# A change to a kernel

A Trainium2 kernel in Tile. Each change is traced through the code before it is run; then its result is given, and at the end why.

## The inputs

From the reference program:

~~~python
D_MODEL = 2048
BATCH = 1
SEQ = 256
DEPTH = 2
DEC_BATCH = 1
DEC_SEQ = 64
PAST_LEN = 256
CHUNK = 64
N_EVEN = (DEPTH + 1) // 2
N_ODD = DEPTH // 2
EPS = 1e-6
SSM_HEAD_DIM = 64
SSM_INNER = D_MODEL
SSM_HEADS = SSM_INNER // SSM_HEAD_DIM
SSM_GROUPS = 4
SSM_STATE = 128
SSM_CONV = 4
SSM_CONV_DIM = SSM_INNER + 2 * SSM_GROUPS * SSM_STATE
ATT_HEAD_DIM = 64
ATT_INNER = D_MODEL
ATT_HEADS = ATT_INNER // ATT_HEAD_DIM
ATT_KV_HEADS = 8
ATT_GROUP = ATT_HEADS // ATT_KV_HEADS
KV_DIM = ATT_KV_HEADS * ATT_HEAD_DIM
WINDOW = 128
CONV_WIDTH = 2 * D_MODEL
SHORT_CONV = 3
EVEN_PROJ = 2 * SSM_INNER + 2 * SSM_GROUPS * SSM_STATE + SSM_HEADS + 2 * ATT_INNER + 2 * KV_DIM
EVEN_MIX = SSM_INNER + ATT_INNER
kernel_name = "hybrid_ssd_swa_shortconv_stream_step"
_drawn_inputs = setup_inputs
def setup_inputs(seed: int = 0) -> dict:
    key = jax.random.key(seed)
    ks = jax.random.split(key, 32)
    def nrm(k, shape, s=1.0):
        return s * jax.random.normal(k, shape, jnp.float32)
    D = D_MODEL
    dt0 = jnp.exp(jax.random.uniform(ks[13], (N_EVEN, SSM_HEADS), jnp.float32, math.log(1e-3), math.log(1e-1)))
    return {
        'x_prompt': nrm(ks[0], (BATCH, SEQ, D)),
        'x_sample': nrm(ks[1], (DEC_BATCH, DEC_SEQ, D)),
        'c_prompt': nrm(ks[2], (BATCH, D)),
        'c_sample': nrm(ks[3], (DEC_BATCH, D)),
        'cache_k': nrm(ks[4], (N_EVEN, DEC_BATCH, WINDOW, ATT_KV_HEADS, ATT_HEAD_DIM)),
        'cache_v': nrm(ks[5], (N_EVEN, DEC_BATCH, WINDOW, ATT_KV_HEADS, ATT_HEAD_DIM)),
        'state_conv_a': nrm(ks[6], (N_EVEN, DEC_BATCH, SSM_CONV - 1, SSM_CONV_DIM)),
        'state_ssm': nrm(ks[7], (N_EVEN, DEC_BATCH, SSM_HEADS, SSM_HEAD_DIM, SSM_STATE), 0.1),
        'state_conv_c': nrm(ks[8], (N_ODD, DEC_BATCH, SHORT_CONV - 1, CONV_WIDTH)),
        'w_ada': nrm(ks[9], (DEPTH, D, 3 * D), D ** -0.5),
        'b_ada': nrm(ks[10], (DEPTH, 3 * D), 0.01),
        'norm_pre': 1.0 + nrm(ks[11], (DEPTH, D), 0.1),
        'norm_post': 1.0 + nrm(ks[12], (DEPTH, D), 0.1),
        'w_in_even': nrm(ks[14], (N_EVEN, D, EVEN_PROJ), D ** -0.5),
        'conv_a_w': nrm(ks[15], (N_EVEN, SSM_CONV, SSM_CONV_DIM), SSM_CONV ** -0.5),
        'conv_a_b': nrm(ks[16], (N_EVEN, SSM_CONV_DIM), 0.1),
        'dt_bias': dt0 + jnp.log(-jnp.expm1(-dt0)),
        'a_log': jnp.log(jax.random.uniform(ks[17], (N_EVEN, SSM_HEADS), jnp.float32, 1.0, 16.0)),
        'd_skip': 1.0 + nrm(ks[18], (N_EVEN, SSM_HEADS), 0.1),
        'norm_ssm': 1.0 + nrm(ks[19], (N_EVEN, SSM_INNER), 0.1),
        'sinks': nrm(ks[20], (N_EVEN, ATT_HEADS)),
        'w_out_even': nrm(ks[21], (N_EVEN, EVEN_MIX, D), EVEN_MIX ** -0.5),
        'w_in_odd': nrm(ks[22], (N_ODD, D, 4 * CONV_WIDTH), D ** -0.5),
        'conv_c_w': nrm(ks[23], (N_ODD, SHORT_CONV, CONV_WIDTH), SHORT_CONV ** -0.5),
        'w_out_odd': nrm(ks[24], (N_ODD, CONV_WIDTH, D), CONV_WIDTH ** -0.5),
    }
def setup_inputs(seed=0):
    import zlib
    import numpy as np
    out = dict(_drawn_inputs(seed))
    spreads = {}
    factors = {'sinks': 8.0}
    for name, (base, spread) in spreads.items():
        noise = np.random.default_rng([zlib.crc32(name.encode()), seed]).standard_normal(out[name].shape)
        drawn = base * np.exp(spread * noise) if base else spread * noise
        out[name] = __import__('jax').numpy.asarray(drawn.astype(out[name].dtype))
    for name, factor in factors.items():
        out[name] = (out[name] * factor).astype(out[name].dtype)
    return out
~~~

## The kernel

This version passes the check below. Parts that the changes do not touch are left out, as marked.

~~~python
from contextlib import ExitStack
import concourse.bass as bass
import concourse.tile as tile
from concourse import mybir
from concourse.masks import make_identity
from concourse._compat import with_exitstack
F32 = mybir.dt.float32
F32R = mybir.dt.float32r
I32 = mybir.dt.int32
AF = mybir.ActivationFunctionType
ALU = mybir.AluOpType
AX = mybir.AxisListType
PSUM = bass.MemoryType.PSUM
D = 2048
KT = D // 128
TP, TS = 256, 64
T = TP + TS
NH = 32
NEG = -1.0e30
EPS = 1e-6
LOOK = 2
SPE = 18
AHEAD = 3
RATE_0, RATE_A, RATE_B, RATE_C, RATE_D = 0.24, 0.55, 0.2, 0.6, 0.14
SEGS = ((0, 0, TP), (1, TP, T))
@with_exitstack
def hybrid_stream_step(ctx: ExitStack, tc: tile.TileContext, i, o):
    nc = tc.nc
    V, S, G, PE = nc.vector, nc.scalar, nc.gpsimd, nc.tensor
    const = ctx.enter_context(tc.tile_pool(name="const", bufs=1))
    wp = ctx.enter_context(tc.tile_pool(name="wp", bufs=3))
    act = ctx.enter_context(tc.tile_pool(name="act", bufs=21))
    psm = ctx.enter_context(tc.tile_pool(name="psm", bufs=3, space=PSUM))
    pss = ctx.enter_context(tc.tile_pool(name="pss", bufs=4, space=PSUM))
    psa = ctx.enter_context(tc.tile_pool(name="psa", bufs=1, space=PSUM))
    dram = ctx.enter_context(tc.tile_pool(name="dram", bufs=1, space=bass.MemoryType.DRAM))
    wk = ctx.enter_context(tc.tile_pool(name="wk", bufs=2))
    ev = ExitStack()
    sp = [ev.enter_context(tc.tile_pool(name="spe", bufs=SPE)), 512]
    def gtile(name, dt=F32):
        return act.tile([128, 4, T], dt, tag="G", name=name)
    def stile(shape, name):
        t = sp[0].tile([128, sp[1]], F32, tag="S", name=name)
        n = 1
        for d in shape[1:]:
            n *= d
        t = t[:, 0:n]
        if len(shape) == 3:
            t = t.rearrange("p (a b) -> p a b", a=shape[1])
        return t[0 : shape[0]]
    def mmps(name):
        return psm.tile([128, T], F32, tag="mm", name=name)
    def sps(shape, name):
        return pss.tile(shape, F32, tag="sm", name=name)
    def load(name, ap, pool=None, eng=None):
        t = (pool or const).tile(list(ap.shape), F32, name=name)
        (eng or nc.sync).dma_start(t, ap)
        return t
    cT = load("cT", i["cT"])
    xin = [gtile(f"x{g}") for g in range(4)]
    for g in range(4):
        nc.sync.dma_start(xin[g], i["xT"][:, 4 * g : 4 * g + 4, :])
    w0 = [act.tile([128, 4, 256], F32, tag="G", name=f"w0_{n}") for n in range(8)]
    for n in range(4):
        nc.sync.dma_start(w0[n], i["wada0"][n])
    early = [wp.tile([128, 16, 128], F32, tag="w", name=f"early{n}") for n in range(2)]
# ... lines 67 to 74 left out
    ident = const.tile([128, 128], F32, name="ident")
    make_identity(nc, ident)
    ones = const.tile([128, 128], F32, name="ones")
    V.memset(ones, 1.0)
    tri = const.tile([128, 128], F32, name="tri")
    G.affine_select(tri, ones, pattern=[[1, 128]], base=0, channel_multiplier=-1, compare_op=ALU.is_ge, fill=0.0)
    cs = const.tile([128, KT, 32], F32, name="cs")
    V.memset(cs, 0.0)
    S.activation(cs[:, :, 0:2], cT, AF.Silu)
    es = const.tile([128, 2, 32], F32, name="es")
    V.memset(es, 0.0)
    for s in range(2):
        V.memset(es[:, s, s : s + 1], 1.0)
    jobs, tasks, wait = [], [], [0]
    side = {"gen": None, "rate": 0.0, "due": 0.0}
    def tick():
        if side["gen"]:
            side["due"] += side["rate"]
            while side["due"] >= 1.0:
                side["due"] -= 1.0
                if next(side["gen"], None) is None:
                    side["gen"] = None
                    break
        if tasks:
            wait[0] -= 1
            if wait[0] <= 0:
                step()
    def step():
        w = next(tasks[0], None)
        if w is None:
            tasks.pop(0)
            w = 1
        wait[0] = w
    def run():
        for _ in jobs.pop(0)():
            tick()
    def flush():
        while jobs:
            run()
    def finish_tasks():
        while tasks:
            step()
    def finish_side():
        while side["gen"] and next(side["gen"], None) is not None:
            pass
        side["gen"] = None
    def split(dst_h, dst_l, src):
        S.activation(dst_h, src, AF.Copy)
        V.tensor_tensor(dst_l, src, dst_h.bitcast(F32), op=ALU.subtract)
    def block(src, name, entries, h, pool=wp):
        if early:
            w = early.pop(0)
        else:
            w = pool.tile([128, 16 if pool is wp else 8, 128], F32, tag="w" if pool is wp else "G", name=name)
            nc.sync.dma_start(w[:, 0 : len(entries), :], src)
        for hf in range(len(entries) // 8):
            wh = wp.tile([128, 8, 128], F32R, tag="wh", name=f"{name}h{hf}")
            wl = wp.tile([128, 8, 128], F32R, tag="wl", name=f"{name}l{hf}")
            split(wh, wl, w[:, 8 * hf : 8 * hf + 8, :])
            def mm(wh=wh, wl=wl, part=entries[8 * hf : 8 * hf + 8]):
                for n, (get, kt, st, en, then) in enumerate(part):
                    ps = get()
                    xh, xl = h[0][kt // 4][:, kt % 4, :], h[1][kt // 4][:, kt % 4, :]
                    PE.matmul(ps, lhsT=wh[:, n, :], rhs=xh, start=st, stop=False)
                    PE.matmul(ps, lhsT=wh[:, n, :], rhs=xl, start=False, stop=False)
                    PE.matmul(ps, lhsT=wl[:, n, :], rhs=xh, start=False, stop=en)
                    if then:
                        then(ps)
                    if n % 4 == 3:
                        yield
            jobs.append(mm)
            while len(jobs) > LOOK:
                run()
    def once(name, make=mmps):
        got = []
        def get():
            if not got:
                got.append(make(name))
            return got[0]
        return get
    def unit(src, name, h, then):
        get = once("p" + name)
        block(src, "w" + name, [(get, k, k == 0, k == 15, then if k == 15 else None) for k in range(16)], h)
    def pair(src, name, h, k0, then):
        en = []
        for n in range(2):
            get = once(f"p{name}{n}")
            en += [(get, k0 + k, k == 0, k == 7, then[n] if k == 7 else None) for k in range(8)]
        block(src, "w" + name, en, h)
    mod = [const.tile([128, 3, KT, 2], F32, name=f"mod{l}") for l in range(2)]
    ada_ps = {}
    def ada_pe(l, b, sub, make=None, end=True, raw=None):
        if sub == 0:
            ada_ps[b] = make(f"adap{b}")[:, 0:128] if make else psa.tile([128, 128], F32, tag="ada", name=f"adap{l}_{b}")
        ps = ada_ps[b]
        w = raw
        if raw is None:
            w = wp.tile([128, 4, 512], F32, tag="w", name=f"adaw{l}_{b}_{sub}")
            nc.sync.dma_start(w, i["wada"][l, b, sub])
        for k in range(4):
            kt = 4 * sub + k
            for q in range(4):
                PE.matmul(ps[32 * q : 32 * q + 32, :], lhsT=cs[:, kt, :],
                          rhs=(w[k] if raw else w[:, k, :])[:, 128 * q : 128 * q + 128],
                          start=kt == 0, stop=kt == 15)
        if sub == 3 and end:
            ada_end(l, b, ps)
    def ada_side(blocks):
        kts = [(l, b, kt) for l, b in blocks for kt in range(16)]
        raw = {}
        def fetch(n):
            if n < len(kts):
                l, b, kt = kts[n]
                raw[n] = stile([128, 512], f"adas{l}_{b}_{kt}")
                nc.sync.dma_start(raw[n], i["wada"][l, b, kt // 4, :, kt % 4, :])
        for n in range(AHEAD):
            fetch(n)
        yield 1
        acc = None
        for n, (l, b, kt) in enumerate(kts):
            fetch(n + AHEAD)
            w = raw.pop(n)
            if kt == 0:
                acc = [stile([128, 512], f"adac{l}_{b}_{s}") for s in range(2)]
            for s in range(2):
                c = cs[:, kt, s : s + 1]
                if kt == 0:
                    V.tensor_scalar(acc[s], w, c, None, op0=ALU.mult)
                else:
                    V.scalar_tensor_tensor(acc[s], w, c, acc[s], op0=ALU.mult, op1=ALU.add)
            if kt == 15:
                ps = psa.tile([128, 128], F32, tag="ada", name=f"adap{l}_{b}")
                for s in range(2):
                    for q in range(4):
                        PE.matmul(ps[32 * q : 32 * q + 32, :], lhsT=es[:, s, :],
                                  rhs=acc[s][:, 128 * q : 128 * q + 128], start=s == 0, stop=s == 1)
                ada_end(l, b, ps)
            yield 1
    def ada_end(l, b, ps, one=None):
        row = wk.tile([128, 128], F32, tag="arow", name=f"adar{l}_{b}_{one}")
        nr = 128 if one is None else 64
        S.activation(row[0:nr], ps[0:nr], AF.Copy)
        pt = sps([128, 128], f"adat{l}_{b}_{one}")
        PE.transpose(pt[:, 0:nr], row[0:nr], ident[0:nr, 0:nr])
        got = pt.rearrange("p (q s) -> p q s", q=4)[:, :, 0:2]
        if one is not None:
            for m in range(2):
                V.tensor_scalar(mod[0][:, m, one, :], got[:, m, :], bada[:, 0, m, one : one + 1],
                                gpre[:, 0, one : one + 1] if m else 1.0, op0=ALU.add, op1=ALU.mult)
        elif b < 8:
            dst = mod[l][:, 0:2, 2 * b : 2 * b + 2, :]
            bia = bada[:, l, 0:2, 2 * b : 2 * b + 2]
            V.tensor_tensor(dst, got.rearrange("p (m t) s -> p m t s", m=2),
                            bia.unsqueeze(3).to_broadcast([128, 2, 2, 2]), op=ALU.add)
            V.tensor_tensor(dst[:, 1], dst[:, 1],
                            gpre[:, l, 2 * b : 2 * b + 2].unsqueeze(2).to_broadcast([128, 2, 2]),
                            op=ALU.mult)
        else:
            t0 = 4 * (b - 8)
            dst = mod[l][:, 2, t0 : t0 + 4, :]
            V.tensor_tensor(dst, got, bada[:, l, 2, t0 : t0 + 4].unsqueeze(2).to_broadcast([128, 4, 2]),
                            op=ALU.add)
            V.tensor_tensor(dst, dst, gpost[:, l, t0 : t0 + 4].unsqueeze(2).to_broadcast([128, 4, 2]),
                            op=ALU.mult)
    TB = ((0, 0, 128), (128, 0, 128), (192, 64, 64))
    def rstd(ps, n, name, table=False):
        v = wk.tile([128, 3], F32, tag="rv", name=name + "v")
        vh = wk.tile([128, 3], F32, tag="rh", name=name + "h")
        y = wk.tile([128, 3], F32, tag="ry", name=name + "y")
        t = wk.tile([128, 3], F32, tag="rt", name=name + "t")
        V.tensor_scalar(v, ps, 1.0 / n, EPS, op0=ALU.mult, op1=ALU.add)
        V.tensor_scalar(vh, ps, -0.5 / n, -0.5 * EPS, op0=ALU.mult, op1=ALU.add)
        if table:
            S.activation(t, v, AF.Sqrt)
            V.reciprocal(y, t)
        else:
            V.tensor_scalar(t.bitcast(I32), v.bitcast(I32), 1, None, op0=ALU.logical_shift_right)
            V.tensor_scalar(y.bitcast(I32), t.bitcast(I32), -1.0, float(0x5F3759DF), op0=ALU.mult, op1=ALU.add)
        for _ in range(1 if table else 3):
            V.tensor_tensor(t, y, y, op=ALU.mult)
            V.tensor_tensor(t, t, vh, op=ALU.mult)
            V.scalar_tensor_tensor(y, t, 1.5, y, op0=ALU.add, op1=ALU.mult)
        dg = wk.tile([128, 3, 128], F32, tag="dg", name=name + "d", bufs=1)
        pb = sps([128, T], name + "b")
        for b, (t0, c0, n_) in enumerate(TB):
            V.tensor_scalar(dg[:, b, :], ident, y[:, b : b + 1], None, op0=ALU.mult)
            PE.matmul(pb[:, t0 + c0 : t0 + c0 + n_], lhsT=ones, rhs=dg[:, b, c0 : c0 + n_], start=True, stop=True)
        return pb
    def by_token(acc, name, one):
        ps = sps([128, 3], name)
        for b, (t0, _, _) in enumerate(TB):
            PE.matmul(ps[:, b : b + 1], lhsT=acc[:, t0 : t0 + 128], rhs=one, start=True, stop=True)
        return ps
    def sumsq(acc, t, first, name):
        sq = stile([128, T], name)
        S.activation(sq, t, AF.Square)
        if first:
            V.tensor_copy(acc, sq)
        else:
            V.tensor_tensor(acc, acc, sq, op=ALU.add)
    def modulate(xt, rs, l, k0, nk, h):
        for kt in range(k0, k0 + nk):
            g, k = kt // 4, kt % 4
            if k == 0:
                h[0].append(gtile(f"hh{l}_{g}", F32R))
                h[1].append(gtile(f"hl{l}_{g}", F32R))
            t = stile([128, T], f"mt{l}_{kt}")
            for s, a, b in SEGS:
                sc, sh = mod[l][:, 1, kt, s : s + 1], mod[l][:, 0, kt, s : s + 1]
                hi = h[0][g][:, k, a:b]
                V.scalar_tensor_tensor(t[:, a:b], xt[g][:, k, a:b], sc, rs[:, a:b], op0=ALU.mult, op1=ALU.mult)
                S.activation(hi, t[:, a:b], AF.Identity, bias=sh)
                V.scalar_tensor_tensor(h[1][g][:, k, a:b], t[:, a:b], sh, hi.bitcast(F32),
                                       op0=ALU.add, op1=ALU.subtract)
    first = [(0, b, sub) for b in range(8) for sub in range(4)]
    sums = [stile([128, T], f"ss{n}") for n in range(2)]
    for k in range(KT):
        sumsq(sums[k % 2], xin[k // 4][:, k % 4, :], k < 2, f"ss0_{k}")
    acc0 = sums[0]
    V.tensor_tensor(acc0, acc0, sums[1], op=ALU.add)
    rsb = stile([128, T], "rsb")
    S.activation(rsb, rstd(by_token(acc0, "ss0t", ones[:, 0:1]), D, "r0"), AF.Copy)
    del first[0:4]
    del first[-4:]
    def ada_first(t):
        ps = psa.tile([128, 128], F32, tag="ada", name=f"adaf{t}")
        for kt in range(16):
            for q in range(2):
                PE.matmul(ps[32 * q : 32 * q + 32, :], lhsT=cs[:, kt, :],
                          rhs=w0[4 * t + kt // 4][:, kt % 4, 128 * q : 128 * q + 128], start=kt == 0, stop=kt == 15)
        ada_end(0, 0, ps, t)
    ada_first(0)
    ep = ev.enter_context(tc.tile_pool(name="ep", bufs=1))
    kT = [stile([128, 448], f"kT{p}") for p in range(4)]
    vt = [stile([128 if n < 3 else 64, 512], f"vt{n}") for n in range(4)]
    for p in range(4):
        G.dma_start(kT[p][:, 256:384], i["cachekT"][:, p, :])
    G.dma_start(vt[2], i["cachev"])
    sinks = load("sinks", i["sinksT"], ep, G)
    cw = load("cw", i["convaw"], ep, G)
    cb = load("cb", i["convab"], ep, G)
    dskip = load("dskip", i["dskipT"], ep, G)
    nssm = load("nssm", i["normssm"], ep, G)
    dtb = load("dtb", i["dtb"], ep, G)
    cprev = load("cprev", i["cprev"], ep, G)
    alog = ep.tile([128, NH], F32, name="alog")
    G.dma_start(alog, i["alog"].to_broadcast([128, NH]))
    nca = ep.tile([128, 24, 2, 3], F32, name="nca")
    h0 = ([], [])
    acc = [gtile(f"acc{g}") for g in range(2)]
    qps = {p: act.tile([128, 5, 4, 64], F32, tag="G", name=f"q{p}") for p in range(2)}
    gps = {p: gtile(f"g{p}") for p in range(2)}
    PIECES = ((0, 1), (1, 1), (2, 2), (4, 4), (8, 4), (12, 4))
    def start_unit(n, ps, j):
        g, u = n // 4, n % 4
        if g < 2:
            a = dst = acc[g][:, u, :]
        elif g % 2 == 0:
            a = dst = qps[g // 2 - 1][:, :, u, :]
            ps = ps.rearrange("p (c t) -> p c t", c=5)
        else:
            a = dst = gps[g // 2 - 1][:, u, :]
        if j == 0:
            S.activation(a, ps, AF.Copy)
            return
        end = j == len(PIECES) - 1
        if end and g == 0:
            for s0, s1, d0 in ((0, 256, 0), (256, 320, 384)):
                V.tensor_tensor(kT[u][:, d0 : d0 + s1 - s0], ps[:, s0:s1], a[:, s0:s1], op=ALU.add)
            G.dma_start(o["nk"][:, u, 0, :], kT[u][:, 128:256])
            G.dma_start(o["nk"][:, u, 1, :], kT[u][:, 320:448])
            return
        if end and g == 1:
            dst = stile([128, T], f"vT{u}")
        V.tensor_tensor(dst, ps, a, op=ALU.add)
        if end and g == 1:
            for m, t0, nt in ((0, 0, 128), (1, 128, 128), (3, 256, 64)):
                pt = sps([128, 128], f"vp{u}_{m}")
                PE.transpose(pt[0:nt, :], dst[:, t0 : t0 + nt], ident)
                S.activation(vt[m][:, 128 * u : 128 * u + 128], pt[0:nt, :], AF.Copy)
    modulate(xin, rsb, 0, 0, 1, h0)
    for j, (k0, nk) in enumerate(PIECES):
        nxt = PIECES[j + 1] if j + 1 < len(PIECES) else None
        left = [2 * nxt[1] if nxt and j else 0]
        aside = j == len(PIECES) - 2
        if aside:
            left[0] -= 4
        if j == 1:
            side["gen"], side["rate"] = ada_side([(0, 7)]), RATE_0
        total = left[0]
        def then(n, ps, j=j, left=left, total=total, nxt=nxt):
            start_unit(n, ps, j)
            if j == 0 and n == 8:
                ada_first(1)
                modulate(xin, rsb, 0, 1, 1, h0)
            while left[0] and (total - left[0]) < total * (n + 1) / 19:
                ada_pe(*first.pop(0))
                left[0] -= 1
                if not left[0] and not aside:
                    modulate(xin, rsb, 0, *nxt, h0)
            if aside and n == 17:
                finish_side()
                modulate(xin, rsb, 0, *nxt, h0)
        src = i["ws1"][k0] if nk == 1 else i["ws2"] if nk == 2 else i["ws4"][k0 // 4 - 1]
        nu = 8 if nk == 1 else 16 // nk
        for g in range(24 // nu):
            en = []
            for u in range(nu):
                n = nu * g + u
                get = once(f"s{j}_{n}")
                en += [(get, k0 + k, k == 0, k == nk - 1,
                        (lambda ps, n=n, f=then: f(n, ps)) if k == nk - 1 else None) for k in range(nk)]
            block(src[g], f"ws{j}{g}", en, h0, act if j < 2 else wp)
    side["gen"] = ada_side([(0, b) for b in range(8, 12)] + [(1, b) for b in range(5)])
    later = [(1, b, sub) for b in range(5, 8) for sub in range(4)]
    side["rate"] = RATE_A
    CH = (
        (0, 0, 64, 0, ((0, 64),)),
        (64, 0, 128, 0, ((0, 128),)),
        (128, 0, 192, 0, ((0, 128), (1, 64))),
        (192, 64, 192, 64, ((0, 128), (1, 128))),
        (256, 256, 192, 0, ((2, 128), (3, 64))),
    )
    yah, yal = [None] * 4, [None] * 4
    def attention(p):
        qp, gp = qps.pop(p), gps.pop(p)
        S.activation(gp, gp, AF.Silu)
        ya = gtile(f"ya{p}")
        sk = sinks[:, p, :]
        prs = {}
        def scores(c):
            q0, k0, nk, c0, vb = CH[c]
            nm = f"{p}_{c}"
            ss = [sps([128, 2, 256], f"s{nm}{h}") for h in range(2)]
            for u in range(2):
                for h in range(2):
                    PE.matmul(ss[h][:, u, 0:nk], lhsT=qp[64 * h : 64 * h + 64, c, 2 * u : 2 * u + 2, :],
                              rhs=kT[p][64 * h : 64 * h + 64, k0 : k0 + nk], start=True, stop=True)
            mx = wk.tile([128, 4], F32, tag="mx", bufs=4, name=f"mx{nm}")
            for h in range(2):
                V.tensor_reduce(mx[:, 2 * h : 2 * h + 2], ss[h][:, :, 0:nk], axis=AX.X, op=ALU.max)
            V.scalar_tensor_tensor(mx, mx, 0.125, sk, op0=ALU.mult, op1=ALU.max)
            V.tensor_scalar(mx, mx, -1.0, None, op0=ALU.mult)
            pe = wk.tile([128, 4], F32, tag="es", bufs=4, name=f"es{nm}")
            V.tensor_tensor(pe, sk, mx, op=ALU.add)
            pr = [stile([128, 2, 256], f"pr{nm}{h}") for h in range(2)]
            sm = wk.tile([128, 4], F32, tag="sum", bufs=4, name=f"sum{nm}")
            for u in range(4):
                S.activation(pr[u // 2][:, u % 2, c0 : c0 + nk], ss[u // 2][:, u % 2, 0:nk], AF.Exp,
                             bias=mx[:, u : u + 1], scale=0.125, accum_out=sm[:, u : u + 1])
            S.activation(pe, pe, AF.Exp)
# ... lines 426 to 430 left out
            for h in range(2):
                V.tensor_tensor(pr[h][:, :, c0 : c0 + nk], pr[h][:, :, c0 : c0 + nk],
                                sm[:, 2 * h : 2 * h + 2].unsqueeze(2).to_broadcast([128, 2, nk]), op=ALU.mult)
            prs[c] = pr
        def turn(c):
            pr = prs.pop(c)
            pts = []
            for n, (_, kk) in enumerate(CH[c][4]):
                pp = sps([128, 4, 128], f"pt{p}_{c}{n}")
                for u in range(4):
                    PE.transpose(pp[0:kk, u, :], pr[u // 2][:, u % 2, 128 * n : 128 * n + kk], ident)
                pt = stile([128, 4, 128], f"pts{p}_{c}{n}")
                (S.activation(pt[0:kk], pp[0:kk], AF.Copy) if n == 0 else V.tensor_copy(pt[0:kk], pp[0:kk]))
                pts.append(pt)
            prs[c] = pts
        def values(c):
            pts, q0, vb = prs.pop(c), CH[c][0], CH[c][4]
            po = sps([128, 4, 64], f"o{p}_{c}")
            for n, (b, kk) in enumerate(vb):
                for h in range(2):
                    d0 = 128 * p + 64 * h
                    PE.matmul(po[64 * h : 64 * h + 64], lhsT=vt[b][0:kk, d0 : d0 + 64],
                              rhs=pts[n][0:kk, 2 * h : 2 * h + 2, :], start=n == 0, stop=n == len(vb) - 1)
            V.tensor_tensor(ya[:, :, q0 : q0 + 64], po, gp[:, :, q0 : q0 + 64], op=ALU.mult)
        for n in range(7):
            if n < 5:
                scores(n)
            yield 1
            if n >= 2:
                values(n - 2)
            yield 1
            if 1 <= n < 6:
                turn(n - 1)
            yield 1
        yah[p], yal[p] = gtile(f"yah{p}", F32R), gtile(f"yal{p}", F32R)
        split(yah[p], yal[p], ya)
    wie = i["wie"]
    flush()
    G.dma_start(o["nv"][0], vt[1])
    G.dma_start(o["nv"][1, 0:64], vt[2][64:128, :])
    G.dma_start(o["nv"][1, 64:128], vt[3])
    tasks += [attention(0), attention(1)]
    for p in range(2, 4):
        qps[p] = act.tile([128, 5, 4, 64], F32, tag="G", name=f"q{p}")
        gps[p] = gtile(f"g{p}")
        for r in range(8):
            def then(ps, p=p, r=r):
                if r < 4:
                    S.activation(qps[p][:, :, r, :], ps.rearrange("p (c t) -> p c t", c=5), AF.Copy)
                else:
                    S.activation(gps[p][:, r - 4, :], ps, AF.Copy)
                if r == 7:
                    tasks.append(attention(p))
            unit(wie[8 * p - 16 + r], f"q{p}{r}", h0, then)
    BL = ((0, 128), (128, 128), (256, 64))
    acs_b = dram.tile([3, NH, 128], F32, name="acs_b")
    acs_t = dram.tile([NH, T], F32, name="acs_t")
    dt = ep.tile([128, 3, NH], F32, name="dt")
    acum = ep.tile([128, 3, NH], F32, name="acum")
    te = ep.tile([128, 3, NH], F32, name="te")
    dec = ep.tile([128, 3, NH], F32, name="dec")
    def steps(ps):
        dtr = stile([32, T], "dtr")
        V.tensor_scalar(dtr, ps[0:32, :], dtb[:, 0:1], None, op0=ALU.add)
        tasks.append(time_steps(dtr))
    def time_steps(dtr):
        yield 1
        pd = sps([128, 3, NH], "dtp")
        V.memset(dt, 0.0)
        for b, (t0, nt) in enumerate(BL):
            PE.transpose(pd[0:nt, b, :], dtr[:, t0 : t0 + nt], ident[0:32, 0:32])
            V.tensor_copy(dt[0:nt, b, :], pd[0:nt, b, :])
        yield 1
        e_ = stile([128, 3, NH], "spe")
        s_ = stile([128, 3, NH], "sps")
        q_ = stile([128, 3, NH], "spq")
        S.activation(e_, dt, AF.Abs)
        S.activation(e_, e_, AF.Exp, scale=-1.0)
        V.tensor_scalar(s_, e_, 2.0, None, op0=ALU.add)
        V.reciprocal(s_, s_)
        V.tensor_tensor(s_, s_, e_, op=ALU.mult)
        V.tensor_tensor(q_, s_, s_, op=ALU.mult)
        V.tensor_scalar(e_, q_, 2.0 / 17, 2.0 / 15, op0=ALU.mult, op1=ALU.add)
        for n in (13, 11, 9, 7, 5, 3, 1):
            V.tensor_tensor(e_, e_, q_, op=ALU.mult)
            V.tensor_scalar(e_, e_, 2.0 / n, None, op0=ALU.add)
        V.tensor_tensor(e_, e_, s_, op=ALU.mult)
        V.scalar_tensor_tensor(dt, dt, 0.0, e_, op0=ALU.max, op1=ALU.add)
        ealog = stile([128, NH], "ealog")
        S.activation(ealog, alog, AF.Exp)
        dta = stile([128, 3, NH], "dta")
        V.scalar_tensor_tensor(dta, dt, -1.0, ealog.unsqueeze(1).to_broadcast([128, 3, NH]),
                               op0=ALU.mult, op1=ALU.mult)
        V.memset(dta[64:128, 2, :], 0.0)
        yield 5
        acp = sps([128, 2, 3, NH], "acp")
        PE.matmul(acp[:, 0], lhsT=tri, rhs=dta, start=True, stop=True)
        PE.matmul(acp[:, 1], lhsT=ones, rhs=dta, start=True, stop=True)
        V.tensor_copy(acum, acp[:, 0])
        V.tensor_tensor(te, acp[:, 1], acum, op=ALU.subtract)
        S.activation(te, te, AF.Exp)
        S.activation(dec, acp[:, 1], AF.Exp)
        V.tensor_scalar(acum, acum, -1.0, None, op0=ALU.mult)
        atp = sps([32, T], "atp")
        for b, (t0, nt) in enumerate(BL):
            PE.matmul(atp[:, t0 : t0 + nt], lhsT=dta[0:nt, b, :], rhs=tri[0:nt, 0:nt], start=True, stop=True)
        at = stile([32, T], "acumT")
        V.tensor_copy(at, atp)
        G.dma_start(acs_t, at)
        for b, (t0, nt) in enumerate(BL):
            G.dma_start(acs_b[b, :, 0:nt], at[:, t0 : t0 + nt])
    unit(wie[16], "dt", h0, steps)
    bTs, cTs, xss, zs = {}, {}, {}, {}
    def conv(ci, dst):
        def then(ps):
            xp = stile([128, 326], f"xp{ci}")
            G.memset(xp[:, 0:3], 0.0)
            G.tensor_copy(xp[:, 259:262], cprev[:, ci, :])
            S.activation(xp[:, 3:259], ps[:, 0:256], AF.Copy)
            S.activation(xp[:, 262:326], ps[:, 256:320], AF.Copy)
            G.tensor_copy(nca[:, ci, 0, :], xp[:, 256:259])
            G.tensor_copy(nca[:, ci, 1, :], xp[:, 323:326])
            cv = stile([128, 323], f"cv{ci}")
            S.activation(cv, xp[:, 0:323], AF.Identity, scale=cw[:, ci, 0:1], bias=cb[:, ci : ci + 1])
            for n in range(1, 3):
                V.scalar_tensor_tensor(cv, xp[:, n : n + 323], cw[:, ci, n : n + 1], cv, op0=ALU.mult, op1=ALU.add)
            for d0, c0, n in ((0, 0, 256), (256, 259, 64)):
                V.scalar_tensor_tensor(dst[:, d0 : d0 + n], xp[:, c0 + 3 : c0 + 3 + n], cw[:, ci, 3:4],
                                       cv[:, c0 : c0 + n], op0=ALU.mult, op1=ALU.add)
        return then
    ysh, ysl = [None] * 4, [None] * 4
    def ssd(g):
        bT, cT_, xs, z = bTs.pop(g), cTs.pop(g), xss.pop(g), zs.pop(g)
        hs = slice(8 * g, 8 * g + 8)
        sgs, xds, xws, bts, hst = {}, {}, {}, {}, [None]
        y = gtile(f"y{g}")
        def fetch(b):
            t0, nt = BL[b]
            sgs[b] = [stile([128, 4, 128], f"sg{g}_{b}{n}")[0:nt, :, 0:nt] for n in range(2)]
            for n in range(2):
                sg = sgs[b][n]
                h0_ = 8 * g + 4 * n
                G.dma_start(sg, acs_b[b : b + 1, h0_ : h0_ + 4, 0:nt].to_broadcast([nt, 4, nt]))
                G.affine_select(sg, sg, pattern=[[0, 4], [1, nt]], base=0, channel_multiplier=-1,
                                compare_op=ALU.is_ge, fill=NEG)
        def decay(b):
            nt = BL[b][1]
            for n in range(2):
                for h in range(4):
                    hd = 8 * g + 4 * n + h
                    S.activation(sgs[b][n][:, h, :], sgs[b][n][:, h, :], AF.Exp, bias=acum[0:nt, b, hd : hd + 1])
        def inputs(b):
            t0, nt = BL[b]
            nm = f"{g}_{b}"
            bc = [nt, 8, 64]
            px = sps([128, 8, 64], "px" + nm)
            for n in range(4):
                PE.transpose(px[0:nt, 2 * n : 2 * n + 2, :], xs[:, n, t0 : t0 + nt], ident)
            xds[b] = stile([128, 8, 64], "xd" + nm)[0:nt]
            V.tensor_tensor(xds[b], px[0:nt], dt[0:nt, b, hs].unsqueeze(2).to_broadcast(bc), op=ALU.mult)
            xws[b] = stile([128, 8, 64], "xw" + nm)[0:nt]
            V.tensor_tensor(xws[b], xds[b], te[0:nt, b, hs].unsqueeze(2).to_broadcast(bc), op=ALU.mult)
            pb = sps([128, 128], "pb" + nm)
            PE.transpose(pb[0:nt], bT[:, t0 : t0 + nt], ident)
            bts[b] = wk.tile([128, 128], F32, tag="bt", name="bt" + nm)
            S.activation(bts[b][0:nt], pb[0:nt], AF.Copy)
        def mix(b):
            t0, nt = BL[b]
            pcb = sps([128, 128], f"cb{g}_{b}")
            PE.matmul(pcb[0:nt, 0:nt], lhsT=bT[:, t0 : t0 + nt], rhs=cT_[:, t0 : t0 + nt], start=True, stop=True)
            for sg in sgs[b]:
                V.tensor_tensor(sg, sg, pcb[0:nt, 0:nt].unsqueeze(1).to_broadcast([nt, 4, nt]), op=ALU.mult)
        def outputs(b):
            t0, nt = BL[b]
            xd, sg = xds.pop(b), sgs.pop(b)
            yc = y[:, :, t0 : t0 + nt]
            if b == 2:
                hst[0] = stile([128, 8, 64], f"hs{g}")
                G.dma_start(hst[0], i["ssmT"][:, hs, :])
            if b:
                po = sps([128, 4, 128], f"yo{g}_{b}")[:, :, 0:nt]
                for n in range(4):
                    PE.matmul(po[:, n, :], lhsT=hst[0][:, 2 * n : 2 * n + 2, :], rhs=cT_[:, t0 : t0 + nt],
                              start=True, stop=True)
                for n in range(2):
                    V.tensor_tensor(yc[:, 2 * n : 2 * n + 2], po[:, 2 * n : 2 * n + 2],
                                    ea[n][:, :, t0 - 128 : t0 - 128 + nt], op=ALU.mult)
            pd = sps([128, 4, 128], f"yd{g}_{b}")[:, :, 0:nt]
            for h in range(8):
                PE.matmul(pd[64 * (h % 2) : 64 * (h % 2) + 64, h // 2, :], lhsT=xd[:, h, :],
                          rhs=sg[h // 4][:, h % 4, :], start=True, stop=True)
            if b:
                V.tensor_tensor(yc, yc, pd, op=ALU.add)
            else:
                S.activation(yc, pd, AF.Copy)
        def states(b):
            nt = BL[b][1]
            pst = sps([128, 8, 64], f"st{g}_{b}")
            PE.matmul(pst, lhsT=bts.pop(b)[0:nt, :], rhs=xws.pop(b), start=True, stop=True)
            hn = stile([128, 8, 64], f"h{g}_{b}")
            if b:
                V.tensor_tensor(hn, hst[0], dec[:, b, hs].unsqueeze(2).to_broadcast([128, 8, 64]), op=ALU.mult)
                V.tensor_tensor(hn, hn, pst, op=ALU.add)
                G.dma_start(o["nssm"][:, b - 1, hs, :], hn)
            else:
                S.activation(hn, pst, AF.Copy)
            hst[0] = hn
        fetch(0)
# ... lines 639 to 701 left out
    def group_z(g):
        zs[g] = gtile(f"z{g}")
        for n in range(4):
            unit(wie[17 + 10 * g + n], f"z{g}{n}", h0,
                 lambda ps, g=g, n=n: S.activation(zs[g][:, n, :], ps, AF.Copy))
    def group_xbc(g):
        bTs[g], cTs[g], xss[g] = stile([128, T], f"bT{g}"), stile([128, T], f"cT{g}"), gtile(f"xs{g}")
        for n in range(6):
            f = conv(16 + g, bTs[g]) if n == 0 else conv(20 + g, cTs[g]) if n == 1 else conv(4 * g + n - 2, xss[g][:, n - 2, :])
            def then(ps, f=f, n=n):
                f(ps)
                if n == 5:
                    tasks.append(ssd(g))
            unit(wie[21 + 10 * g + n], f"x{g}{n}", h0, then)
    group_z(0)
    ya = (yah, yal)
    for n in range(KT):
        def then(ps, n=n):
            if n % 4 == 0:
                ot[n // 4] = gtile(f"o{n // 4}")
            S.activation(ot[n // 4][:, n % 4, :], ps, AF.Copy)
# ... lines 723 to 730 left out
    facc = wk.tile([128, T], F32, tag="facc", name="facc0", bufs=1)
    def close(n, l, ps):
        t = ot[n // 4][:, n % 4, :]
        V.tensor_tensor(t, ps, t, op=ALU.add)
        sumsq(facc, t, n == 0, f"fq{l}{n}")
        if n == KT - 3:
            S.activation(wk.tile([128, 1], F32, tag="rt", name=f"table{l}"), facc[:, 0:1], AF.Sqrt)
        for s, a, b in SEGS:
            S.activation(t[:, a:b], t[:, a:b], AF.Identity, scale=mod[l][:, 2, n, s : s + 1])
    def add(n, ps):
        t = ot[n // 4][:, n % 4, :]
        V.tensor_tensor(t, ps, t, op=ALU.add)
# ... lines 743 to 759 left out
    od = ctx.enter_context(tc.tile_pool(name="od", bufs=1))
    sp[:] = ctx.enter_context(tc.tile_pool(name="spo", bufs=11)), 512
    x1 = [od.tile([128, 4, T], F32, name=f"x1_{g}") for g in range(4)]
    ccw = load("ccw", i["convcw"], od, G)
    cprevc = load("cprevc", i["cprevc"], od, G)
    ncc = od.tile([128, 32, 2, 2], F32, name="ncc")
# ... lines 766 to 768 left out
        def start(ns):
            for n in ns:
                PE.matmul(pa[n], lhsT=ident, rhs=xs[n // 4][:, n % 4, :], start=True, stop=False)
        start(pe[0:2])
        sums = by_token(facc, f"rp{l}t", ones[:, 0:1])
# ... lines 774 to 817 left out
    def wc_block(j):
        en = []
        for n in range(4):
            en += [(p4[n], 4 * j + k, j == 0 and k == 0, j == 3 and k == 3,
                    (lambda ps, n=n: channels(0, n, ps)) if j == 3 and k == 3 else None) for k in range(4)]
        block(i["wc"][j], f"wc{j}", en, h1)
    pq = mmps("x1s")
    def square(n, t):
        sq = stile([128, T], f"x1q{n}")
        S.activation(sq, t, AF.Square)
        PE.matmul(pq, lhsT=ones, rhs=sq, start=n == 0, stop=n == KT - 1)
    def more(n=1):
        for _ in range(n):
            if later:
                ada_pe(*later.pop(0), make=mmps, end=False)
# ... lines 833 to 837 left out
    sums = by_token(row, "r1t", ones[0:1, 0:1])
# ... lines 839 to 846 left out
    for c in range(32):
        if c % 4 == 0:
            def fresh(c=c):
                for m in range(2):
                    yo[m][c // 4 % 4] = gtile(f"y{m}{c}", F32R)
                return iter(())
# ... lines 853 to 860 left out
        if c == 15:
            for n in range(KT):
                def then(ps, n=n):
                    if n % 4 == 0:
                        ot[n // 4] = gtile(f"oo{n // 4}")
                    S.activation(ot[n // 4][:, n % 4, :], ps, AF.Copy)
                unit(i["woo"][n, 0], f"od{n}", yo, then)
    facc = wk.tile([128, T], F32, tag="facc", name="facc1", bufs=1)
# ... lines 869 to 873 left out
    def store(n, t):
        if n >= 12:
            nc.sync.dma_start(o["y"][:, n : n + 1, :], x1[3][:, n - 12 : n - 11, :])
        elif n % 2:
            nc.sync.dma_start(o["y"][:, n - 1 : n + 1, :], x1[n // 4][:, n % 4 - 1 : n % 4 + 1, :])
    residual(1, x1, store, [PE, G, V, G] * 3 + [PE, G, G, V])
def _layout(a):
# ... lines 881 to 883 left out
    def units(w, cols):
        k = w.shape[0] // 128
        return c(w.reshape(k, 128, w.shape[1])[:, :, cols].transpose(2, 1, 0, 3))
    def byfeat(v, *shape):
        return c(v.reshape(*shape, -1, 128).transpose(len(shape) + 1, *range(len(shape) + 1)))
    r = {}
# ... lines 890 to 896 left out
    r["wada"] = c(w[:, :, :, :, tiles, :].transpose(0, 4, 1, 3, 2, 5, 6)).reshape(2, 12, 4, 128, 4, 512)
# ... lines 898 to 917 left out
    wi = np.concatenate([a["w_in_even"][0], np.zeros((D, 1), np.float32)], 1)
    def pieces(w, nk):
        n = 16 // nk
        return w.reshape(-1, n, 128, n, nk, 128).transpose(3, 0, 2, 1, 4, 5).reshape(n, -1, 128, 16, 128)
# ... lines 922 to 951 left out
_OUTS = {
# ... lines 953 to 959 left out
def kernel(**inputs):
# ... lines 961 to 965 left out
    ins = {n: nc.dram_tensor(f"in_{n}", a.shape, F32, kind="ExternalInput").ap() for n, a in arrays.items()}
    outs = {n: nc.dram_tensor(f"out_{n}", s, F32, kind="ExternalOutput").ap() for n, s in _OUTS.items()}
# ... lines 968 to 973 left out
    nk = r["nk"].transpose(2, 3, 1, 0).reshape(2, 1, 1, 128, 8, 64)
    nv = r["nv"].reshape(2, 1, 1, 128, 8, 64)
    nca = r["nca"].transpose(2, 3, 1, 0).reshape(2, 1, 1, 3, 3072)
    nssm = r["nssm"].transpose(1, 2, 3, 0).reshape(2, 1, 1, 32, 64, 128)
    ncc = r["ncc"].transpose(2, 3, 1, 0).reshape(2, 1, 1, 2, 4096)
    first, second = ([c(v[s]) for v in (nk, nv, nca, nssm, ncc)] for s in range(2))
    return (c(y[None, :TP]), c(y[None, TP:]), *first, *second)
~~~

## The check

Each version is built for the chip and then run in the instruction-level simulator with its race detector on. The run must end, and the outputs must be finite and agree with the reference within bounds. A version can fail by a data race, a semaphore race, a deadlock, NaN or inf, wrong values, a read of memory that it has not written, or a refusal by the build. The simulator fills memory that was never written with NaN and refuses most reads of bytes that still belong to an earlier tile. Tile gives a tile its slot at its first write; tiles of one tag take their slots in the order in which the code first writes them, while other ready work may be reordered; a deadlock over slots is found when the kernel is built.

## Change 1, to the kernel above

~~~diff
--- before.py
+++ after.py
@@ -237,13 +237,16 @@
             V.tensor_tensor(dst, dst, gpost[:, l, t0 : t0 + 4].unsqueeze(2).to_broadcast([128, 4, 2]),
                             op=ALU.mult)
     TB = ((0, 0, 128), (128, 0, 128), (192, 64, 64))
-    def rstd(ps, n, name, table=False):
+    def rstd(ps, n, name, table=False, base=None):
         v = wk.tile([128, 3], F32, tag="rv", name=name + "v")
         vh = wk.tile([128, 3], F32, tag="rh", name=name + "h")
         y = wk.tile([128, 3], F32, tag="ry", name=name + "y")
         t = wk.tile([128, 3], F32, tag="rt", name=name + "t")
-        V.tensor_scalar(v, ps, 1.0 / n, EPS, op0=ALU.mult, op1=ALU.add)
-        V.tensor_scalar(vh, ps, -0.5 / n, -0.5 * EPS, op0=ALU.mult, op1=ALU.add)
+        if base is None:
+            V.tensor_scalar(v, ps, 1.0 / n, EPS, op0=ALU.mult, op1=ALU.add)
+        else:
+            V.scalar_tensor_tensor(v, ps, 1.0 / n, base, op0=ALU.mult, op1=ALU.add)
+        V.tensor_scalar(vh, v, -0.5, None, op0=ALU.mult)
         if table:
             S.activation(t, v, AF.Sqrt)
             V.reciprocal(y, t)
@@ -265,6 +268,10 @@
         for b, (t0, _, _) in enumerate(TB):
             PE.matmul(ps[:, b : b + 1], lhsT=acc[:, t0 : t0 + 128], rhs=one, start=True, stop=True)
         return ps
+    def mean(ps, n, name):
+        b = wk.tile([128, 3], F32, tag="rb", name=name)
+        V.tensor_scalar(b, ps, 1.0 / n, EPS, op0=ALU.mult, op1=ALU.add)
+        return b
     def sumsq(acc, t, first, name):
         sq = stile([128, T], name)
         S.activation(sq, t, AF.Square)
@@ -290,12 +297,25 @@
     sums = [stile([128, T], f"ss{n}") for n in range(2)]
     for k in range(KT):
         sumsq(sums[k % 2], xin[k // 4][:, k % 4, :], k < 2, f"ss0_{k}")
-    acc0 = sums[0]
-    V.tensor_tensor(acc0, acc0, sums[1], op=ALU.add)
+    S.activation(wk.tile([128, 1], F32, tag="rt", name="table"), ones[:, 0:1], AF.Sqrt)
+    base = mean(by_token(sums[0], "ss0a", ones[:, 0:1]), D, "r0m")
+    rsp = rstd(by_token(sums[1], "ss0t", ones[:, 0:1]), D, "r0", True, base)
     rsb = stile([128, T], "rsb")
-    S.activation(rsb, rstd(by_token(acc0, "ss0t", ones[:, 0:1]), D, "r0"), AF.Copy)
+    S.activation(rsb, rsp, AF.Copy)
     del first[0:4]
     del first[-4:]
+    fetched = []
+    def ada_fetch(depth):
+        while first and len(fetched) < depth:
+            q = first.pop(0)
+            t = [act.tile([128, 2, 512], F32, tag="G", name=f"adaw{q[1]}_{q[2]}{m}") for m in range(2)]
+            for m in range(2):
+                nc.sync.dma_start(t[m], i["wada"][q[0], q[1], q[2]][:, 2 * m : 2 * m + 2, :])
+            fetched.append((q, [t[k // 2][:, k % 2, :] for k in range(4)]))
+    def ada_next(depth):
+        q, raw = fetched.pop(0)
+        ada_pe(*q, raw=raw)
+        ada_fetch(depth)
     def ada_first(t):
         ps = psa.tile([128, 128], F32, tag="ada", name=f"adaf{t}")
         for kt in range(16):
@@ -307,18 +327,20 @@
     ep = ev.enter_context(tc.tile_pool(name="ep", bufs=1))
     kT = [stile([128, 448], f"kT{p}") for p in range(4)]
     vt = [stile([128 if n < 3 else 64, 512], f"vt{n}") for n in range(4)]
-    for p in range(4):
-        G.dma_start(kT[p][:, 256:384], i["cachekT"][:, p, :])
-    G.dma_start(vt[2], i["cachev"])
-    sinks = load("sinks", i["sinksT"], ep, G)
-    cw = load("cw", i["convaw"], ep, G)
-    cb = load("cb", i["convab"], ep, G)
-    dskip = load("dskip", i["dskipT"], ep, G)
-    nssm = load("nssm", i["normssm"], ep, G)
-    dtb = load("dtb", i["dtb"], ep, G)
-    cprev = load("cprev", i["cprev"], ep, G)
+    sinks, cw, cb, dskip, nssm, cprev = (ep.tile(list(i[n].shape), F32, name=n) for n in
+                                         ("sinksT", "convaw", "convab", "dskipT", "normssm", "cprev"))
+    dtb = ep.tile([64, 1], F32, name="dtb")
     alog = ep.tile([128, NH], F32, name="alog")
-    G.dma_start(alog, i["alog"].to_broadcast([128, NH]))
+    def load_later():
+        for p in range(4):
+            G.dma_start(kT[p][:, 256:384], i["cachekT"][:, p, :])
+        G.dma_start(vt[2], i["cachev"])
+        G.memset(dtb, 0.0)
+        G.dma_start(dtb[0:32], i["dtb"])
+        for t, n in ((sinks, "sinksT"), (cw, "convaw"), (cb, "convab"), (dskip, "dskipT"), (nssm, "normssm"),
+                     (cprev, "cprev")):
+            G.dma_start(t, i[n])
+        G.dma_start(alog, i["alog"].to_broadcast([128, NH]))
     nca = ep.tile([128, 24, 2, 3], F32, name="nca")
     h0 = ([], [])
     acc = [gtile(f"acc{g}") for g in range(2)]
@@ -342,7 +364,10 @@
             for s0, s1, d0 in ((0, 256, 0), (256, 320, 384)):
                 V.tensor_tensor(kT[u][:, d0 : d0 + s1 - s0], ps[:, s0:s1], a[:, s0:s1], op=ALU.add)
             G.dma_start(o["nk"][:, u, 0, :], kT[u][:, 128:256])
-            G.dma_start(o["nk"][:, u, 1, :], kT[u][:, 320:448])
+            gate = G.dma_start(o["nk"][:, u, 1, :], kT[u][:, 320:448])
+            if u == 0:
+                with tc.issue_after(gate.ins):
+                    load_later()
             return
         if end and g == 1:
             dst = stile([128, T], f"vT{u}")
@@ -352,7 +377,8 @@
                 pt = sps([128, 128], f"vp{u}_{m}")
                 PE.transpose(pt[0:nt, :], dst[:, t0 : t0 + nt], ident)
                 S.activation(vt[m][:, 128 * u : 128 * u + 128], pt[0:nt, :], AF.Copy)
-    modulate(xin, rsb, 0, 0, 1, h0)
+    DEPTH = (1, 2, 4, 3, 2, 0)
+    modulate(xin, rsp, 0, 0, 1, h0)
     for j, (k0, nk) in enumerate(PIECES):
         nxt = PIECES[j + 1] if j + 1 < len(PIECES) else None
         left = [2 * nxt[1] if nxt and j else 0]
@@ -367,21 +393,25 @@
             if j == 0 and n == 8:
                 ada_first(1)
                 modulate(xin, rsb, 0, 1, 1, h0)
+                ada_fetch(DEPTH[0])
             while left[0] and (total - left[0]) < total * (n + 1) / 19:
-                ada_pe(*first.pop(0))
-                left[0] -= 1
+                for _ in range(2 if j > 1 else 1):
+                    ada_next(DEPTH[j])
+                    left[0] -= 1
                 if not left[0] and not aside:
                     modulate(xin, rsb, 0, *nxt, h0)
             if aside and n == 17:
                 finish_side()
                 modulate(xin, rsb, 0, *nxt, h0)
+        if j:
+            ada_fetch(DEPTH[j])
         src = i["ws1"][k0] if nk == 1 else i["ws2"] if nk == 2 else i["ws4"][k0 // 4 - 1]
         nu = 8 if nk == 1 else 16 // nk
         for g in range(24 // nu):
             en = []
             for u in range(nu):
                 n = nu * g + u
-                get = once(f"s{j}_{n}")
+                get = once(f"s{j}_{n}", mmps if n % 5 < 3 else lambda name: sps([128, T], name))
                 en += [(get, k0 + k, k == 0, k == nk - 1,
                         (lambda ps, n=n, f=then: f(n, ps)) if k == nk - 1 else None) for k in range(nk)]
             block(src[g], f"ws{j}{g}", en, h0, act if j < 2 else wp)
@@ -489,16 +519,18 @@
     acum = ep.tile([128, 3, NH], F32, name="acum")
     te = ep.tile([128, 3, NH], F32, name="te")
     dec = ep.tile([128, 3, NH], F32, name="dec")
+    two = ep.tile([64, NH], F32, name="two")
+    V.tensor_tensor(two, ident[0:64, 0:32], ident[0:64, 32:64], op=ALU.add)
     def steps(ps):
-        dtr = stile([32, T], "dtr")
-        V.tensor_scalar(dtr, ps[0:32, :], dtb[:, 0:1], None, op0=ALU.add)
+        dtr = stile([64, T], "dtr")
+        V.tensor_scalar(dtr, ps[0:64, :], dtb[:, 0:1], None, op0=ALU.add)
         tasks.append(time_steps(dtr))
     def time_steps(dtr):
         yield 1
         pd = sps([128, 3, NH], "dtp")
         V.memset(dt, 0.0)
         for b, (t0, nt) in enumerate(BL):
-            PE.transpose(pd[0:nt, b, :], dtr[:, t0 : t0 + nt], ident[0:32, 0:32])
+            PE.matmul(pd[0:nt, b, :], lhsT=dtr[:, t0 : t0 + nt], rhs=two, start=True, stop=True)
             V.tensor_copy(dt[0:nt, b, :], pd[0:nt, b, :])
         yield 1
         e_ = stile([128, 3, NH], "spe")
@@ -539,7 +571,30 @@
         G.dma_start(acs_t, at)
         for b, (t0, nt) in enumerate(BL):
             G.dma_start(acs_b[b, :, 0:nt], at[:, t0 : t0 + nt])
-    unit(wie[16], "dt", h0, steps)
+    def dt_unit(src, h, then):
+        w = wp.tile([128, 16, 128], F32, tag="w", name="wdt")
+        nc.sync.dma_start(w, src)
+        get = once("pdt")
+        for hf in range(2):
+            wh = wp.tile([128, 8, 128], F32R, tag="wh", name=f"wdt{hf}")
+            part = w[:, 8 * hf : 8 * hf + 8, :]
+            S.activation(wh, part, AF.Copy)
+            V.tensor_tensor(wh[:, :, 32:64], part[:, :, 0:32], wh[:, :, 0:32].bitcast(F32), op=ALU.subtract)
+            def mm(hf=hf, wh=wh):
+                ps = get()
+                for n in range(8):
+                    kt = 8 * hf + n
+                    for m in range(2):
+                        PE.matmul(ps[0:96], lhsT=wh[:, n, 0:96], rhs=h[m][kt // 4][:, kt % 4, :],
+                                  start=kt == 0 and m == 0, stop=kt == 15 and m == 1)
+                    if n % 4 == 3:
+                        yield
+                if hf:
+                    then(ps)
+            jobs.append(mm)
+            while len(jobs) > LOOK:
+                run()
+    dt_unit(wie[16], h0, steps)
     bTs, cTs, xss, zs = {}, {}, {}, {}
     def conv(ci, dst):
         def then(ps):
~~~

### Trace

1. The hunks in order.
 - `rstd`: gains `base`; `vh` now comes from `v`. Tags rv, rh, ry, rt.
 - `mean`: new wk tag rb, [128, 3].
 - Opening norm: two `by_token` results, the Sqrt path, `rsp` kept in PSUM, `rsb` copied from it.
 - `ada_fetch`/`ada_next`: pairs of [128, 2, 512] tiles in act tag G, passed to `ada_pe` as `raw`.
 - `load_later`: the loads of kT columns 256:384, vt[2] and the small ep tables become a function; `dtb` becomes [64, 1].
 - `start_unit`: `load_later()` is called after the second nk store of u == 0.
 - `DEPTH`, with paired `ada_next` calls; the first modulate reads `rsp`.
 - `once`: two units in five take their PSUM from pss.
 - `two`, `steps`, `time_steps`, `dt_unit`: dt gets a 64-row form.

2. `rstd`. With base = sums0/D + EPS, `v` = ps/D + base, the same mean of squares as before. `vh` = -0.5 v. Sqrt, reciprocal and one Newton step follow. The `scalar_tensor_tensor` has one PSUM tensor (`ps`) and one SBUF tensor (`base`), which respects the limit of one PSUM tensor input per VectorE instruction that the Trainium skill's PSUM page states. The same holds in `modulate` with `rs=rsp`: xt is in SBUF and rsp in PSUM. Legal.

3. pss slots before the first modulate: ss0a, ss0t, r0b, then adat from `ada_first(0)`. That is four with bufs=4, and the first two are already read by then. The rsp bank is free after the copy to `rsb` and the first modulate. No cycle.

4. Is `fetched` ever empty at `pop(0)`? `first` holds 24 entries (b = 1..6). The consumption is 4 at j=1, 8 at j=2, 8 at j=3 and 4 at j=4, the sum being 24. `ada_fetch(2)` at the head of j=1 primes it; every `ada_next` refills to its depth. At j=4: len 3, pop to 2, pop to 1 and refill to 2, then the last two at n=9. Never empty. Pairs divide 8, 8 and 4, so `left[0]` lands on 0 exactly.

5. Could the G tag run out (21 slots)? A G tile is 4*320*4 = 5120 B; the fetch tiles take 4096 B.
 - Head of j=1: LOOK = 2 leaves two j=0 jobs pending. Live: xin 4, w0[4:8] 4, hh0/hl0 2, acc 2, making 12; plus 4 fetched gives 16. qps0 makes 17, then `ada_first(1)` frees four.
 - Head of j=2: xin 4, h 2, acc/q/g 6, fetched 8, making 20.
 - j=2, n=14: xin 3 (xin0 ended with kt 3), h 2, 6, fetched 8, making 19; hh1 and hl1 make 21, then xin1 ends.
 - j=3: xin 2, h 4, 6, fetched 6, making 18, plus 2.
 The peak is exactly 21. The act weight tiles of j < 2 end at their split. Lines 67 to 74 are left out; from the printed lines it fits.

6. psa has one slot. Does the (0, 7) side job open its bank while an `ada_pe` group is open? Its last step is the 17th `next`. At rate 0.24 that needs 71 ticks, and j=0's last two jobs through j=4 give 4+6+12+24+24 = 70. So `finish_side()` at j=4, n=17 does it. The b=6 group closes at n=9. They do not overlap.

7. pss as accumulators: a unit opens, runs its nk entries and is read in `then` before the next one opens. One open unit plus one adat or vp tile is two of four slots. [128, 320] fp32 is 1280 B, within a bank. Closed by `get = once(...)` giving each unit its own tile.

8. `dt_unit`. Columns 0:32 of wh hold the high part. The VectorE line writes columns 32:64 with `part[:, :, 0:32]` minus the high part. The matmul fills 96 rows with both h halves, start at kt=0, m=0 and stop at kt=15, m=1. `dtr` takes rows 0:64, with the bias only on rows 0:32 because `G.memset(dtb, 0.0)` precedes the load. `two` stacks two identities, so `lhsT=dtr, rhs=two` adds high and low rows. Values keep the precision. `_layout`, which fills the columns past 32 of wie[16], is partly left out; only columns that are never read depend on it.

9. Moved loads: who writes each before its first read? sinks is read in `attention`, after `flush()`; cw, cb and cprev in `conv`; dtb in `steps`; alog in `time_steps`; dskip and nssm in `ssd`; vt[2] in the `o["nv"]` store after `flush()`. All are later in the code than j=5, u=0. That leaves kT.

10. kT columns: 0:256 prompt, 256:384 cache, 384:448 sample. In `start_unit` at j=5, g=0 the VectorE loop writes only `((0, 256, 0), (256, 320, 384))`, that is columns 0:256 and 384:448. Then:
 `G.dma_start(o["nk"][:, u, 0, :], kT[u][:, 128:256])` reads written columns.
 `gate = G.dma_start(o["nk"][:, u, 1, :], kT[u][:, 320:448])` reads 320:448, of which 320:384 is cache.
 The cache was formerly loaded right after the kT tiles were declared. That load now sits in `load_later()`, whose only call is below the gate line: `if u == 0: with tc.issue_after(gate.ins): load_later()`.

11. By unit. u=0: columns 320:384 of kT[0] have no writer before the gate DMA. Does a dependency reorder the two? Tile records accesses in code order, so the read precedes the write and becomes a write-after-read; `issue_after` adds a further edge in the same direction. The load can only follow the read. u=1, 2, 3: `load_later` has already been traced and it loads all four p, so their stores read loaded columns. Only u=0 is bad, and on every schedule.

12. What is in those bytes? kT[0] is a tag S tile of 18 slots, and its first write is now the VectorE add at j=5. Before that the S tag served two sums, 16 squares, rsb, `mt` tiles and the adas tiles, far more than 18, so the slot has been used by an earlier tile. Columns 320:384 (256 B per partition) still belong to that tile, and the simulator refuses the read. Had the slot been fresh, the bytes would be unwritten NaN. Either way the read itself is the fault.

13. Does the build stop earlier? `gate.ins` with `issue_after` keeps an edge on the Pool engine, consistent with code order, so no cycle. The first writes of kT[0], then kT[1..3] and vt[2], come late but each has a free S slot as earlier stiles end; no cycle shows in the printed lines.

14. Weighing: the norm, fetch, PSUM and dt parts close. The certain fault is the u=0 nk store reading kT[0] columns 320:384 before the cache load that was moved below it. The forecast is a refused read of bytes that kT[0] has not written, ahead of any comparison of values.

Verdict before the run: it reads memory that it has not written, or goes out of bounds (chance of passing: 3 in 100).

### Result

The version read memory that it had not written, or went out of bounds.

~~~text
RuntimeError: Attempt to read data for sbuf tensor kT0_261 (id: 58) accessed memory that's potentially conflicting with
  - adas0_7_9_1518 (line 43, id: 202)
~~~

## Trying a fix

Step 11, with step 12 for the slot, found this fault: kT0_261 (id 58) is kT[0], and adas0_7_9_1518 (line 43, id 202) is the slot's earlier tile. The cache must precede the second nk store; gating on the first keeps the delay.

~~~diff
--- before.py
+++ after.py
@@ -364,9 +364,9 @@
             for s0, s1, d0 in ((0, 256, 0), (256, 320, 384)):
                 V.tensor_tensor(kT[u][:, d0 : d0 + s1 - s0], ps[:, s0:s1], a[:, s0:s1], op=ALU.add)
-            G.dma_start(o["nk"][:, u, 0, :], kT[u][:, 128:256])
-            gate = G.dma_start(o["nk"][:, u, 1, :], kT[u][:, 320:448])
+            gate = G.dma_start(o["nk"][:, u, 0, :], kT[u][:, 128:256])
             if u == 0:
                 with tc.issue_after(gate.ins):
                     load_later()
+            G.dma_start(o["nk"][:, u, 1, :], kT[u][:, 320:448])
             return
         if end and g == 1:
~~~

The first nk store reads only columns 128:256, which the VectorE add has written. The cache load follows it, and the second store then waits for columns 256:384, so all of 320:448 is written. No tile is added, and the first-write order of kT and vt stays as it was built. The remaining risk is a value fault later on, perhaps in the 64-row dt form or the ada fetches, which the early stop may have hidden. Chance of passing: 88 in 100.

The patched version passed the check.

The pass confirms that the early store was the fault and that nothing it hid fails the check. It is a cure: the u = 0 store of 320:448 now depends on the load that fills 320:384. The patched version was not run on a chip. In the code that store now stands below the whole of `load_later()`, though of those loads it needs only kT[0]'s. No run tested the change's other hunks alone. The printed code shows no other place to mend.

## Why change 1 failed

The deciding rule is the check's: most reads of bytes that still belong to an earlier tile are refused, this store's among them. Tile orders conflicting accesses to a tile as the code writes them, so a load written below the store cannot feed it. Before the change the loads stood directly below the declarations of `kT` and `vt`, ahead of every store.

By the code a chip would be harmed too: 64 positions of nk, for kT[0], would be stored from stale weight bytes; not run.

The trace in hindsight. Steps 10 to 12 decided it: the column ranges, the trace order and the reused slot.

Step 5's peak of 21 rests partly on left-out lines 67 to 74. Step 8 leaves `_layout` open, and its "columns that are never read" is inexact: the matmul reads columns 64:96 of `wh`, and it is rows 64:96 of its result that are never read. The patched version's pass shows that its dt, fetch and PSUM parts, together, satisfy the check.

To carry over. When a load is moved behind a gating instruction, check column by column that no access traced before the load's new place, the gate included, reads bytes whose values that load was to supply.
